# A change to a kernel

A Trainium2 kernel in raw Bass for eight cores. Each change is traced through the code before it is run; then its result is given, and at the end why.

## The inputs

From the reference program:

~~~python
D_MODEL = 1024
BATCH = 1
SEQ = 1024
DEPTH = 1
HEAD_DIM = 64
N_HEADS_A = 8
N_HEADS_B = 8
N_KV_B = 2
GQA_GROUP = N_HEADS_B // N_KV_B
D_A = N_HEADS_A * HEAD_DIM
D_B = N_HEADS_B * HEAD_DIM
D_KV_B = N_KV_B * HEAD_DIM
D_MIX = D_A + D_B
SPLITS = (D_A, 2 * D_A, 3 * D_A, 4 * D_A, 4 * D_A + D_B, 4 * D_A + D_B + D_KV_B, 4 * D_A + D_B + 2 * D_KV_B)
D_IN = 4 * D_A + 2 * D_B + 2 * D_KV_B
DIL_PATTERNS = ((128, 1), (512, 4), (2048, 16))
BLOCK = 128
GRID_W = 64
ROPE_THETA = 10000.0
N_BUCKETS = 32
MAX_DISTANCE = 1024
PLE_DIM = 256
EPS = 1e-6
NEG_INF = -1e30
kernel_name = "hybrid_dilated_gqa2drope_encoder_layer"
_drawn_inputs = setup_inputs
def setup_inputs(seed: int = 0) -> dict:
    key = jax.random.key(seed)
    ks = jax.random.split(key, 13)
    f32 = jnp.float32
    x = jax.random.normal(ks[0], (BATCH, SEQ, D_MODEL), f32)
    p = jax.random.normal(ks[1], (DEPTH, BATCH, SEQ, PLE_DIM), f32)
    ln_g = 1.0 + 0.02 * jax.random.normal(ks[2], (DEPTH, D_MODEL), f32)
    w_in = jax.random.normal(ks[3], (DEPTH, D_MODEL, D_IN), f32) * D_MODEL ** -0.5
    qn_a = 1.0 + 0.02 * jax.random.normal(ks[4], (DEPTH, HEAD_DIM), f32)
    kn_a = 1.0 + 0.02 * jax.random.normal(ks[5], (DEPTH, HEAD_DIM), f32)
    qn_b = 1.0 + 0.02 * jax.random.normal(ks[6], (DEPTH, HEAD_DIM), f32)
    kn_b = 1.0 + 0.02 * jax.random.normal(ks[7], (DEPTH, HEAD_DIM), f32)
    w_out = jax.random.normal(ks[8], (DEPTH, D_MIX, D_MODEL), f32) * D_MIX ** -0.5
    w_ple = jax.random.normal(ks[9], (DEPTH, PLE_DIM, D_MODEL), f32) * PLE_DIM ** -0.5
    w_pgate = jax.random.normal(ks[10], (DEPTH, D_MODEL, D_MODEL), f32) * D_MODEL ** -0.5
    rel_bias = 0.5 * jax.random.normal(ks[11], (N_BUCKETS, N_HEADS_A), f32)
    return {"x": x, "p": p, "ln_g": ln_g, "w_in": w_in, "qn_a": qn_a, "kn_a": kn_a,
            "qn_b": qn_b, "kn_b": kn_b, "w_out": w_out, "w_ple": w_ple,
            "w_pgate": w_pgate, "rel_bias": rel_bias}
def setup_inputs(seed=0):
    import zlib
    import numpy as np
    out = dict(_drawn_inputs(seed))
    spreads = {}
    factors = {'ln_g': 8.0,
     'qn_a': 8.0,
     'kn_a': 8.0,
     'qn_b': 8.0,
     'kn_b': 8.0,
     'rel_bias': 2.916,
     'p': 3.567,
     'w_ple': 3.582,
     'w_pgate': 5.101}
    for name, (base, spread) in spreads.items():
        noise = np.random.default_rng([zlib.crc32(name.encode()), seed]).standard_normal(out[name].shape)
        drawn = base * np.exp(spread * noise) if base else spread * noise
        out[name] = __import__('jax').numpy.asarray(drawn.astype(out[name].dtype))
    for name, factor in factors.items():
        out[name] = (out[name] * factor).astype(out[name].dtype)
    return out
~~~

## The kernel

This version passes the check below. Parts that the changes do not touch are left out, as marked.

~~~python
import math
from contextlib import ExitStack
import concourse.bass as bass
import numpy as np
from concourse import mybir
F32 = mybir.dt.float32
F32R = mybir.dt.float32r
ACT = mybir.ActivationFunctionType
ALU = mybir.AluOpType
AX = mybir.AxisListType
CORES = 8
P = 128
SEQ = 1024
D_MODEL = 1024
KT = D_MODEL // P
MT = SEQ // P
HD = 64
NA = NB = 8
NKV = 2
# ... lines 20 to 29 left out
PAD_A = TILES_A * P
# ... lines 31 to 46 left out
SLICES = []
# ... lines 48 to 53 left out
def kvb(k):
    return ("in", k, KVB, 256, MT // 2 * (k == KT - 1))
# ... lines 56 to 58 left out
for step in range(KT):
# ... lines 60 to 67 left out
S_VA = len(SLICES)
SLICES += [("in", k, VA, 512, TILES_A * (k == KT - 1)) for k in range(KT)]
V_LAST = 3
STEPS += [range(S_VA + k, S_VA + k + 1) for k in range(KT - V_LAST)]
S_OUT = len(SLICES)
# ... lines 73 to 82 left out
assert S_OUT > LO_RING and (LO_RING - HI_RING) % 2 == 0
LO_CELLS = LO_RING + PAIRS - RING_PAIRS
ACC1, ACC2, ACC3 = 0, 8, 14
ACC_OUT = 20
LATE = 30
def in_pair(n):
    return S_OUT - LO_RING + 2 * n + 1 if n < LO_ONLY else S_OUT - RING_PAIRS + n
def lo_cell(s):
    if s < S_OUT:
        return s % LO_RING
    n = (s - S_OUT) % PAIRS
    return in_pair(n) % LO_RING if n < RING_PAIRS else LO_RING + n - RING_PAIRS
def by_pool(s):
    return S_OUT <= s < S_OUT + PAIRS or SLICES[s][0] == "in" and SLICES[s][2] == KVB
# ... lines 97 to 107 left out
STATS = {0: (0, 1), 3: (1, 4), 5: (4, MT + 1)}
def stream_pieces():
    pieces = [("x", 0, -KT, KT + 512), ("w", 0, KA, 512), ("x", 0, 512, 512)]
    for s in range(1, S_OUT):
# ... lines 112 to 116 left out
def stream_place(what, index, c0):
    at = 0
    for piece in stream_pieces():
        if piece[:3] == (what, index, c0):
            return at, piece[3]
        at += P * piece[3]
def hybrid_layer(nc, stream, x_rows, pT, w_out, w_ple, w_pgate, rel_bias,
                 gains_c, ident_c, onehot_c, mask_c, cs_c, out):
    ctx = ExitStack()
    with ctx:
        def alloc(stack, name, shape, dt=F32):
            return stack.enter_context(nc.sbuf_tensor(name, shape, dt))
        def sem(name):
            return ctx.enter_context(nc.semaphore(name))
# ... lines 131 to 138 left out
        QBH = alloc(ctx, "QB_high", [P, NKV, NB // 2, P], F32R)
        QBL = alloc(ctx, "QB_low", [P, NKV, NB // 2, P], F32R)
        gates = alloc(ctx, "gates", [P, D_MODEL])
        x_n2 = alloc(ctx, "x_rows2", [P, D_MODEL])
# ... lines 143 to 153 left out
        with ExitStack() as st:
            KTB = alloc(st, "KTB", [P, NKV, SEQ], F32R)
# ... lines 156 to 162 left out
        with ExitStack() as st:
            VB = alloc(st, "VB", [P, MT, NKV, 2 * HD], F32R)
# ... lines 165 to 175 left out
        with ExitStack() as st:
            alloc(st, "raw_0", [P, 8, 512])
            rawKB = alloc(st, "rawKB", [P, MT, NKV, HD])
# ... lines 179 to 193 left out
        with ExitStack() as st:
            tab_k = alloc(st, "tab_k", [P, 4, MT, HD // 2])
        with ExitStack() as st:
            xo = alloc(st, "x_own", [P, D_MODEL])
        alloc(ctx, "place6", [P, D_MODEL])
        tab_q = alloc(ctx, "tab_q", [P, 4, HD // 2])
        cs = alloc(ctx, "cos_sin", [P, 2, MT, HD // 2])
        with ExitStack() as st:
            hT_in = alloc(st, "hT_loaded", [P, KT, 2 * SEQ + HD])
        with ExitStack() as st:
            hT = alloc(st, "hT", [P, KT, 2 * SEQ + HD], F32R)
        with ExitStack() as st:
            yT = alloc(st, "yT", [P, 2, KT, P], F32R)
            PT = alloc(st, "PT", [P, 2, MT, 2, P], F32R)
            U = alloc(st, "U", [P, BIASES, KEYS_A])
            ynat = alloc(st, "ynat", [P, D_MODEL])
            ysum = alloc(st, "y_sum", [P, 2, 4 * HD])
            OTc = alloc(st, "OT_parts", [P, 2, 2 * P])
            OTs = alloc(st, "OT", [P, 2, P])
            with ExitStack() as inner:
                late_ht_in = alloc(inner, "late_ht_loaded", [P, HT_PAIRS, 2, 512])
            late_ht = alloc(st, "late_ht", [P, HT_PAIRS, 2, 512], F32R)
# ... lines 216 to 221 stand in the diff
        rstd = small[:, 26:26 + MT + 1]
        ones = small[:, 35:36]
        negmax = small[:, 40:56]
        den = small[:, 56:72]
        rden = small[:, 72:88]
        ss = small[:, 96:160].rearrange("p (i h) -> p i h", h=8)
        ssk = small[:, 160:176].rearrange("p (m h) -> p m h", h=NKV)
        relb = small[0:N_BUCKETS, 176:184]
        ps = ctx.enter_context(nc.psum_tensor("ps", [P, 8, 512], F32))
        gain_set = sem("gain_set")
        ident_in = sem("ident_in")
        warm_set = sem("warm_set")
        bias_in = sem("bias_in")
        tables_in = sem("tables_in")
        x_in = [sem(f"x_in{k}") for k in range(KT)]
        xn_in = [sem(f"xn_in{i}") for i in range(ROW_BUFFERS)]
        xn_sq = sem("xn_sq")
        x_first = [sem(f"x_first{i}") for i in range(2)]
        relb_split, onehot_set = sem("relb_split"), sem("onehot_set")
        x_hi, x_lo = sem("x_hi"), sem("x_lo")
        w_in_s = [sem(f"w_in_s{i}") for i in range(LO_CELLS)]
        w_hi, w_lo_pool, w_lo_dve = sem("w_hi"), sem("w_lo_pool"), sem("w_lo_dve")
        w_used, acc_ready = sem("w_used"), sem("acc_ready")
        strip_mm, strip_add, strip_out = sem("strip_mm"), sem("strip_add"), sem("strip_out")
        u_in = [sem(f"u_in{i}") for i in range(BIASES)]
        dve, pool = sem("dve"), sem("pool")
        ones_set = sem("ones_set")
        stat_sum = sem("stat_sum")
        x_root, rstd_ready = sem("x_root"), sem("rstd_ready")
        raw_act, raw_dve = sem("raw_act"), sem("raw_dve")
        item_sq, item_red, item_root, item_norm = sem("item_sq"), sem("item_red"), sem("item_root"), sem("item_norm")
# ... lines 253 to 259 stand in the diff
        s_ready, max_done, exp_done = sem("s_ready"), sem("max_done"), sem("exp_done")
        t_ready, pt_hi, pv_done = sem("t_ready"), sem("pt_hi"), sem("pv_done")
        pt_lo = sem("pt_lo")
        ot_out, ot_done, y_ready = sem("ot_out"), sem("ot_done"), sem("y_ready")
        den_inv, gate_div, y_read, y_done = sem("den_inv"), sem("gate_div"), sem("y_read"), sem("y_done")
        yt_ready, yt_hi, yt_lo = sem("yt_ready"), sem("yt_hi"), sem("yt_lo")
        own_in, p_in, p_split = sem("own_in"), sem("p_in"), sem("p_split")
        xn_add, xn_t, xn_hi, xn_lo = sem("xn_add"), sem("xn_t"), sem("xn_hi"), sem("xn_lo")
        gate_ready = sem("gate_ready")
        sig_done, out_calc, out_dma = sem("sig_done"), sem("out_calc"), sem("out_dma")
        weights = {"out": w_out, "ple": w_ple, "pgate": w_pgate}
        def x_part(part, k, c0, c1):
            return hT[:, k, part * (SEQ + HD) + c0:part * (SEQ + HD) + c1]
        def x_raw(k, c0, c1):
            return hT_in[:, k, SEQ + HD + c0:SEQ + HD + c1]
        def late_place(n):
            return (n >= IN_HT) + (n >= IN_KB) + (n >= IN_VB) - 1
        def high(s):
            n, w = (s - S_OUT) % PAIRS, SLICES[s][3]
            if s < S_OUT:
# ... lines 280 to 285 left out
        def low(s):
            n, w = (s - S_OUT) % PAIRS, SLICES[s][3]
            if s < S_OUT or n < RING_PAIRS:
                return lo_ring[:, lo_cell(s), 0:w]
            return (late_ht, late_kb, late_vb)[late_place(n)][:, n - (IN_HT, IN_KB, IN_VB)[late_place(n)], 1, 0:w]
        def loaded(s):
            n, w = (s - S_OUT) % PAIRS, SLICES[s][3]
            if s < S_OUT or n < RING_PAIRS:
                return lo_ring_in[:, lo_cell(s), 0:w]
            return (late_ht_in, late_kb_in, late_vb_in)[late_place(n)][:, n - (IN_HT, IN_KB, IN_VB)[late_place(n)], 1, 0:w]
        def wait_used(eng, s):
            if SLICES[s][4]:
                eng.wait_ge(acc_ready, sum(q[4] for q in SLICES[:s + 1]))
            else:
                eng.wait_ge(w_used, sum(not q[4] for q in SLICES[:s + 1]))
        def wait_split(eng, s):
            eng.wait_ge(w_lo_pool if by_pool(s) else w_lo_dve, split_count(s))
        def high_free(eng, s):
            if HI_RING <= s < S_OUT:
                wait_used(eng, s - HI_RING)
        def low_free(eng, s):
            n = s - S_OUT
# ... lines 308 to 312 left out
            elif n < IN_KB:
                eng.wait_ge(acc_ready, ACC_OUT)
# ... lines 315 to 322 left out
            eng.wait_ge(w_in_s[lo_cell(s)], 16 * loads)
        N_ITEMS = 10
        def strip_bank(b):
            return ps[0:NA, 7 - b % 2, :]
        def item_bank(j):
            return ps[:, 7 - j % 2, :]
        def item_rows(i):
            return slice(0, HD if i == LAST_M else P)
        def stat_of(m):
            return slice(MT, MT + 1) if m == LAST_M else slice(m, m + 1)
        def item_sum_at(step):
            return SUM_STEP.index(step) if step in SUM_STEP else None
        def item_at(step):
            return ITEM_STEPS.index(step) if step in ITEM_STEPS else None
        def by_act(slices):
            return [s for s in slices if not by_pool(s)]
        def slices_of(step):
            if step < KT - 3:
                return by_act(STEPS[step + 2])
# ... lines 342 to 349 stand in the diff
            if i < TILES_A:
                n = P if i != TILES_A - 1 else LAST_A
                return [(bank[ROWS[g], :].rearrange("p (j n) -> p j n", n=P)[:, :, 0:n],
                         KTA[ROWS[g], g, :, i * P:i * P + n]) for g in range(2)]
            if i < 8:
                high = QAH if i == 6 else QBH
                return [(bank[ROWS[g], :].rearrange("p (j n) -> p j n", n=P), high[ROWS[r], g])
                        for g in range(2) for r in (g, 1 - g)]
            return [(bank[ROWS[g], :], KTB[ROWS[g], g, 512 * (i - 8):512 * (i - 8) + 512]) for g in range(NKV)]
        def item_lows(j):
            i = ITEM_ORDER[j]
            if i < TILES_A:
                return [(src, high, KTA[ROWS[1 - g], g, :, i * P:i * P + src.shape[2]])
                        for g, (src, high) in enumerate(item_highs(j))]
            if i < 8:
                low = QAL if i == 6 else QBL
                return [(src, high, low[ROWS[g], g]) for g, (src, high) in enumerate(item_highs(j)[::2])]
            return [(src, high, KTB[ROWS[1 - g], g, 512 * (i - 8):512 * (i - 8) + 512])
                    for g, (src, high) in enumerate(item_highs(j))]
# ... lines 369 to 375 left out
        def tiles_of(u):
            return TILES_A if u >= NB else MT
        def padded_of(u):
            if u < NB:
                return probs[:, u % 2 * SEQ:u % 2 * SEQ + SEQ]
            at = (u - NB) % 3 * PAD_A
            return probs[:, at:at + PAD_A]
# ... lines 383 to 385 left out
            return u - 2 if u < NB + 2 else u - 3
        def s_banks(u):
            b = 6 if u % 2 == 0 else 0
            return ps[:, b:b + 2, :].rearrange("p b n -> p (b n)")
        def t_tiles(u, b):
            return range(4 * b, min(4 * b + 4, tiles_of(u)))
        def pt_place(u, b, part):
            n = len(t_tiles(u, b))
            return (ps[:, 2 + b, 0:n * P].rearrange("p (t q) -> p t q", q=P), PT[:, u % 2, 4 * b:4 * b + n, part, :])
        OT_BANK = ps[:, 4, 0:2 * P]
        Y_BANK = ps[:, 5, :].rearrange("p (i d) -> p i d", d=2 * HD)
        def y_cols(g):
            c0 = D_MODEL // 2 + 256 * g if g < 2 else 256 * (g - 2)
            return slice(c0, c0 + 256)
        YT_PARTS = (((4, 5, 6, 7), 2), ((0, 1), 3), ((2, 3), 4))
        YT_BANKS = (6, 6, 1)
        OUT_BANKS = (7, 0)
        def yt_place(n, part):
# ... lines 404 to 410 stand in the diff
        def out_cols(n):
            c, c0, c1, _ = PARTS[n]
            return slice(512 * c + c0, 512 * c + c1)
        block = ctx.enter_context(nc.Block())
        @block.sync
        def _(sp):
            def piece(what, index, c0):
                at, n = stream_place(what, index, c0)
                return stream[at:at + P * n].rearrange("(p n) -> p n", n=n)
            def load_slice(s):
                w, k, c0, n, _ = SLICES[s]
                low_free(sp, s)
                rows = piece("w", s, c0) if w == "in" else weights[w][0, k * P:(k + 1) * P, c0:c0 + n]
                sp.dma_start(loaded(s), rows).then_inc(w_in_s[lo_cell(s)], 16)
            constants = [(ident[:, :], ident_c, ident_in), (relb, rel_bias, bias_in),
                         (onehot_in[:, :], onehot_c, bias_in), (strip_s[:, :], mask_c, bias_in)]
            constants += [(gains[:, 0:4].rearrange("p g d -> p (g d)"), gains_c.partition_broadcast(P), tables_in), (cs[:, :], cs_c, tables_in)]
            for s in range(S_GATES):
# ... lines 429 to 441 left out
            for dst, src, arrived in constants:
                sp.dma_start(dst, src).then_inc(arrived, 16)
            for s in range(STEPS[1].stop, S_OUT + 2):
# ... lines 445 to 447 left out
            for s in range(S_OUT + 2, S_OUT + 8):
# ... lines 449 to 451 left out
            def load_bias(h):
                if h >= BIASES:
                    sp.wait_ge(max_done, NB + h - BIASES + 1)
                at = f0 = 0
                for n, keys in STRIP_RUNS:
                    sp.dma_start(U[:, h % BIASES, f0:f0 + n * keys].rearrange("p (n k) -> p n k", k=keys),
                                 bass.AP(strip_t, h * STRIP + at, [[1, P], [keys + P - 1, n], [1, keys]]))\
                        .then_inc(u_in[h % BIASES], 16)
                    at += n * (keys + P - 1)
                    f0 += n * keys
            for s in range(S_OUT + 8, S_OUT + IN_KB):
# ... lines 463 to 467 left out
            for s in range(S_OUT + IN_KB, S_OUT + IN_VB):
                load_slice(s)
            load_bias(BIASES)
            for s in range(S_OUT + IN_VB, S_OUT + PAIRS):
# ... lines 472 to 474 left out
            for s in range(S_OUT + PAIRS, NS):
                load_slice(s)
            for n in range(len(PARTS)):
                sp.wait_ge(out_calc, n + 1)
                sp.dma_start(out[:, out_cols(n)], ofin[:, out_cols(n)]).then_inc(out_dma, 16)
            sp.wait_ge(out_dma, 16 * len(PARTS))
        @block.gpsimd
        def _(gp):
            n = [0]
            def link(ins):
                n[0] += 1
                ins.then_inc(pool, 1)
                gp.wait_ge(pool, n[0])
            gp.memset(msx, 1.0)
            gp.memset(ones, 1.0).then_inc(ones_set, 1)
            def zero_pad(j):
                if j < 2:
                    gp.wait_ge(t_ready, 2 * (NB - 2 + j) + 2)
                gp.memset(probs[:, j * PAD_A + KEYS_A:(j + 1) * PAD_A], 0.0).then_inc(pad_zero, 1)
            def split_slice(s):
                slice_in(gp, s)
                high_free(gp, s)
                link(gp.tensor_copy(high(s), loaded(s)))
                gp.tensor_tensor(low(s), loaded(s), high(s).bitcast(F32), ALU.subtract).then_inc(w_lo_pool, 1)
            def ot_add(u):
                gp.wait_ge(ot_out, u + 1)
                if u >= 2:
                    gp.wait_ge(y_ready, u - 1)
                gp.tensor_tensor(OTs[:, u % 2, :], OTc[:, u % 2, 0:P], OTc[:, u % 2, P:], ALU.add)\
                    .then_inc(ot_done, 1)
            def divide_gate(g):
                gt = gates[:, y_cols(g)].rearrange("p (i d) -> p i d", d=HD)
                gp.wait_ge(den_inv, g + 1)
                gp.wait_ge(gate_silu, 1)
                gp.tensor_tensor(gt, gt, rden[:, 4 * g:4 * g + 4].unsqueeze(2).broadcast_to([P, 4, HD]), ALU.mult)\
                    .then_inc(gate_div, 1)
            def gate_heads(g):
                gp.wait_ge(y_read, g + 1)
                gp.wait_ge(gate_div, g + 1)
                gp.tensor_tensor(ynat[:, y_cols(g)], ysum[:, g % 2, :], gates[:, y_cols(g)], ALU.mult)\
                    .then_inc(y_done, 1)
            def split_p():
                gp.wait_ge(p_in, 16)
                link(gp.tensor_copy(pTr[:, 0], pTs[:, :, :]))
                gp.tensor_tensor(pTr[:, 1], pTs[:, :, :], pTr[:, 0].bitcast(F32), ALU.subtract).then_inc(p_split, 1)
            for s in range(S_GATES, S_VA):
                if s == STEPS[2].stop:
                    gp.wait_ge(bias_in, 48)
# ... lines 523 to 529 stand in the diff
                if u == NB - 1:
                    zero_pad(0)
                if u >= 2:
                    ot_add(u - 2)
                if u % 4 == 3 and u >= 7:
                    gate_heads(u // 4 - 1)
                if u == NB - 1:
                    zero_pad(1)
                if u % 4 == 3 and u < UNITS - 1:
                    divide_gate(u // 4)
                if u == 0:
                    zero_pad(2)
                if u == 8:
                    split_p()
                if u in SPLIT_AT:
                    split_slice(S_OUT + SPLIT_AT[u])
            ot_add(UNITS - 2)
            divide_gate(UNITS // 4 - 1)
            ot_add(UNITS - 1)
            gate_heads(UNITS // 4 - 1)
        @block.scalar
        def _(act):
            def hi_slice(s):
                slice_in(act, s)
                high_free(act, s)
                act.activation(high(s), loaded(s), ACT.Copy).then_inc(w_hi, 1)
# ... lines 556 to 566 left out
            for s in range(S_GATES):
                _, k, col, _, _ = SLICES[s]
                if s == 0:
                    for c in range(2):
                        c0, c1 = 512 * c, 512 * c + 512
                        act.wait_ge(x_first[c], 16)
                        act.activation(x_part(0, 0, c0, c1), x_raw(0, c0, c1), ACT.Copy, scale=x_raw(0, -KT, 1 - KT))\
# ... lines 574 to 577 left out
                if col == KA:
                    act.wait_ge(gain_set, 1)
                    act.wait_ge(x_in[k], 16)
                    act.activation(x_part(0, k, 0, SEQ), x_raw(k, 0, SEQ), ACT.Copy, scale=gT[:, k:k + 1])\
# ... lines 582 to 590 left out
            for m in range(0, 8, 2):
                act.wait_ge(acc_ready, ACC1 + m + 1)
                act.activation(raw[:, m, :], ps[:, m, :], ACT.Copy).then_inc(raw_act, 1)
            def item_squares(j):
                i = ITEM_ORDER[j]
                act.wait_ge(raw_dve if i % 2 else raw_act, i // 2 + 1)
                if j >= 2:
                    act.wait_ge(item_red, j - 1)
                rows = item_rows(i)
                act.activation(sq[rows, j % 2, :], raw[rows, i, :], ACT.Square).then_inc(item_sq, 1)
            def item_rooted(j):
                i = ITEM_ORDER[j]
                rows = item_rows(i)
                act.wait_ge(item_red, j + 1)
                act.wait_ge(stat_sum, 3 if 4 <= i < TILES_A else 2 if 1 <= i < 4 else 1)
                act.activation(ss[rows, i, :], ss[rows, i, :], ACT.Sqrt,
                               bias=eps64[rows, stat_of(i if i < TILES_A else 0)]).then_inc(item_root, 1)
            def item_high(j):
                act.wait_ge(item_t, j + 1)
                if j == 8:
                    act.wait_ge(strip_out, 16)
                for src, dst in item_highs(j):
                    ins = act.activation(dst, src, ACT.Copy)
# ... lines 614 to 630 stand in the diff
                    act.activation(gates[:, 512 * c:512 * c + 512], ps[:, 4 + c, :], ACT.Copy,
                                   scale=rstd[:, 0:1]).then_inc(gate_done, 1)
            def kb_square():
                act.wait_ge(kb_raw, MT // 2)
                act.wait_ge(item_norm, ITEM_ORDER.index(7) + 1)
                act.activation(rope_tmp[:, :, :].rearrange("p t n -> p (t n)"),
                               rawKB[:, :, :, :].rearrange("p m h d -> p (m h d)"), ACT.Square).then_inc(kb_sq, 1)
            for step in range(2 * KT):
                if step < KT and item_sum_at(step - 1) is not None:
                    item_rooted(item_sum_at(step - 1))
                if step == 6:
# ... lines 642 to 653 stand in the diff
                    item_squares(item_sum_at(step + 1))
                for s in slices_of(step):
                    hi_slice(s)
                if item_at(step) is not None and step != KT - 1:
                    item_high(item_at(step))
                for m in SQUARES.get(step, ()):
                    square_rows(m)
                for m in SQUARES.get(step, ()):
                    if m + ROW_BUFFERS < MT:
                        load_rows(m + ROW_BUFFERS)
                if step == KT:
                    kb_square()
                if step == KT + 1:
                    act.wait_ge(kb_sum, 1)
                    act.activation(ssk, ssk, ACT.Sqrt).then_inc(kb_root, 1)
# ... lines 669 to 674 stand in the diff
                m = TILE_ORDER[i]
                act.wait_ge(acc_ready, ACC3 + i + 1)
                rows, src = slice(0, P), ps[:, m, :]
                if m == LAST_M:
                    act.activation(va_end[:, :], ps[HD:, m, :], ACT.Copy).then_inc(va_end_out, 1)
                    act.wait_ge(va_end_sum, 1)
                    rows, src = slice(0, HD), va_end[:, :]
                act.activation(VAT[rows, m, :, 0:HD], src.rearrange("p (h d) -> p h d", d=HD), ACT.Copy,
                               scale=rstd[rows, stat_of(m)]).then_inc(va_hi, 1)
            def exp(u):
                dilated = unit(u)[0]
                act.wait_ge(max_done, u + 1)
                if u >= 2 and not dilated:
                    act.wait_ge(t_ready, 2 * probs_before(u) + 2)
                e = probs_of(u)
                src = e if dilated else s_banks(u)
                act.activation(e, src, ACT.Exp, bias=negmax[:, u:u + 1], scale=-1.0, accum_out=den[:, u:u + 1])\
                    .then_inc(exp_done, 1)
            def pt_high(u, b):
# ... lines 694 to 696 left out
                src, dst = pt_place(u, b, 0)
                act.activation(dst, src, ACT.Copy).then_inc(pt_hi, 1)
            def ot_copy(u):
# ... lines 700 to 702 left out
                act.activation(OTc[:, u % 2, :], OT_BANK, ACT.Copy).then_inc(ot_out, 1)
            def yt_high(n):
                act.wait_ge(yt_ready, n + 1)
                src, dst = yt_place(n, 0)
                act.activation(dst, src, ACT.Copy).then_inc(yt_hi, 1)
# ... lines 708 to 727 left out
            for q in range(PAIRS, LATE):
                if q == PAIRS + 3:
                    yt_high(2)
                hi_slice(S_OUT + q)
            for c in range(2):
                act.wait_ge(xn_t, c + 1)
                act.activation(xnT[:, 0, 4 * c:4 * c + 4, :], ps[:, 2 + c, :].rearrange("p (j n) -> p j n", n=P),
                               ACT.Copy).then_inc(xn_hi, 1)
            for q in range(LATE, NS - S_OUT):
                hi_slice(S_OUT + q)
            for n in range(len(PARTS)):
# ... lines 739 to 741 left out
        def _(dv):
# ... lines 743 to 754 left out
            def tables():
# ... lines 756 to 759 left out
                for t, (tab, odd) in enumerate(((0, 0), (1, 1), (1, 0), (0, 1))):
                    dv.tensor_tensor(tab_q[:, t], cs[:, tab, 0], gains[:, 2, odd::2], ALU.mult)
                    ins = dv.tensor_tensor(tab_k[:, t], cs[:, tab],
                                           gains[:, 3, odd::2].unsqueeze(1).broadcast_to([P, MT, HD // 2]),
# ... lines 764 to 792 left out
            for m in range(1, 8, 2):
                dv.wait_ge(acc_ready, ACC1 + m + 1)
                if m == LAST_M:
                    link(dv.tensor_copy(raw[0:HD, m, :], ps[HD:, m, :]))
                    dv.tensor_tensor(raw[0:HD, m, :], ps[0:HD, m, :], raw[0:HD, m, :], ALU.add).then_inc(raw_dve, 1)
                elif m < 7:
                    dv.tensor_copy(raw[:, m, :], ps[:, m, :]).then_inc(raw_dve, 1)
                else:
                    dv.tensor_copy(raw[:, m, :].rearrange("p (j g d) -> p g j d", g=NKV, d=HD),
                                   ps[:, m, :].rearrange("p (g j d) -> p g j d", g=NKV, d=HD)).then_inc(raw_dve, 1)
# ... lines 803 to 827 left out
                    link(ins)
                    tmp = rope_tmp[:, :, 0:256].rearrange("p t (h d) -> p t h d", d=HD // 2)
                    ins = rope(r[:, :, 0::2], r[:, :, 1::2],
                               lambda t: tab_q[:, t].unsqueeze(1).broadcast_to([P, 8, HD // 2]),
                               tmp[:, 0], tmp[:, 1])
                ins.then_inc(item_norm, 1)
            def item_low(j):
                dv.wait_ge(item_hi, j + 1)
                for src, high, dst in item_lows(j):
                    ins = dv.tensor_tensor(dst, src, high.bitcast(F32), ALU.subtract)
                ins.then_inc(item_lo, 1)
            def strip_sum(b):
                n0, n1 = 512 * b, min(512 * b + 512, STRIP)
                dv.wait_ge(strip_mm, b + 1)
                dv.tensor_tensor(strip_s[:, n0:n1], strip_bank(b)[:, 0:n1 - n0], strip_s[:, n0:n1], ALU.add)\
                    .then_inc(strip_add, 1)
            def row_stats(c0, c1):
                dv.wait_ge(xn_sq, min(c1, MT))
                if c1 > MT:
# ... lines 847 to 856 stand in the diff
            def dense_key_sums():
                dv.wait_ge(kb_sq, 1)
                kb2 = rope_tmp[:, :, :].rearrange("p t n -> p (t n)").rearrange("p (i d) -> p i d", d=HD)
                link(dv.tensor_reduce(ssk.rearrange("p m h -> p (m h)"), kb2, AX.X, ALU.add))
                dv.tensor_tensor(ssk, ssk, eps64[:, 0:MT].unsqueeze(2).broadcast_to([P, MT, NKV]), ALU.add)\
                    .then_inc(kb_sum, 1)
            def dense_keys():
                kb = rawKB[:, :, :, :].rearrange("p m h d -> p (m h) d")
                dv.wait_ge(kb_root, 1)
                link(dv.reciprocal(ssk, ssk))
                link(dv.tensor_tensor(kb, kb, ssk.rearrange("p m h -> p (m h)").unsqueeze(2)
                                      .broadcast_to([P, MT * NKV, HD]), ALU.mult))
                tmp = rope_tmp[:, :, :].rearrange("p t (m h d) -> p t m h d", h=NKV, d=HD // 2)
                rope(rawKB[:, :, :, 0::2], rawKB[:, :, :, 1::2],
                     lambda t: tab_k[:, t].unsqueeze(2).broadcast_to([P, MT, NKV, HD // 2]),
                     tmp[:, 0], tmp[:, 1]).then_inc(kb_norm, 1)
            for step in range(2 * KT):
                if step < KT and item_sum_at(step - 1) is not None:
# ... lines 875 to 880 stand in the diff
                    dv.wait_ge(x_root, 1)
                    dv.reciprocal(rstd, rstd).then_inc(rstd_ready, 1)
                    dv.wait_ge(rstd_ready, 1)
# ... lines 884 to 907 stand in the diff
                    dense_key_sums()
                if step == KT + 1:
                    dense_keys()
            def va_low(i):
                m = TILE_ORDER[i]
                rows, src = slice(0, P), ps[:, m, :]
                if m == LAST_M:
                    dv.wait_ge(va_end_out, 1)
                    dv.tensor_tensor(va_end[:, :], ps[0:HD, m, :], va_end[:, :], ALU.add).then_inc(va_end_sum, 1)
                    rows, src = slice(0, HD), va_end[:, :]
                dv.wait_ge(va_hi, i + 1)
                dv.scalar_tensor_tensor(out=VAT[rows, m, :, HD:], in0=src.rearrange("p (h d) -> p h d", d=HD),
                                        scalar=rstd[rows, stat_of(m)], in1=VAT[rows, m, :, 0:HD].bitcast(F32),
                                        op0=ALU.mult, op1=ALU.subtract).then_inc(va_lo, 1)
            def largest(u):
                dilated, h, _, _ = unit(u)
                dv.wait_ge(s_ready, u + 1)
                if not dilated:
# ... lines 926 to 931 left out
                dv.tensor_tensor_reduce(out=probs_of(u), in0=s_banks(u)[:, 0:KEYS_A], in1=bias,
                                        scale=1.0, scalar=3e38, op0=ALU.add, op1=ALU.min,
                                        accum_out=negmax[:, u:u + 1]).then_inc(max_done, 1)
            def pt_low(u, b):
                dv.wait_ge(pt_hi, 2 * u + b + 1)
                src, dst = pt_place(u, b, 1)
                dv.tensor_tensor(dst, src, pt_place(u, b, 0)[1].bitcast(F32), ALU.subtract).then_inc(pt_lo, 1)
# ... lines 939 to 948 left out
            def yt_low(i):
                dv.wait_ge(yt_hi, i + 1)
                src, dst = yt_place(i, 1)
                dv.tensor_tensor(dst, src, yt_place(i, 0)[1].bitcast(F32), ALU.subtract).then_inc(yt_lo, 1)
# ... lines 953 to 975 left out
            def add_x(c):
                cols = slice(512 * c, 512 * c + 512)
                dv.wait_ge(acc_ready, ACC_OUT + c + 1)
                if c == 0:
                    dv.wait_ge(own_in, 16)
                dv.tensor_tensor(xnew[:, cols], ps[:, OUT_BANKS[c], :], xo[:, cols], ALU.add).then_inc(xn_add, 1)
            def xn_low():
                for c in range(2):
                    dv.wait_ge(xn_hi, c + 1)
                    dv.tensor_tensor(xnT[:, 1, 4 * c:4 * c + 4, :], ps[:, 2 + c, :].rearrange("p (j n) -> p j n", n=P),
                                     xnT[:, 0, 4 * c:4 * c + 4, :].bitcast(F32), ALU.subtract).then_inc(xn_lo, 1)
            for q in range(PAIRS, NS - S_OUT):
# ... lines 988 to 995 left out
                lo_slice(S_OUT + q)
            for i, (c, c0, c1, _) in enumerate(PARTS):
                cols = out_cols(i)
                dv.wait_ge(sig_done, i + 1)
                link(dv.tensor_tensor(sg[:, cols], ps[:, 4 + c, c0:c1], sg[:, cols], ALU.mult))
                dv.tensor_tensor(ofin[:, cols], sg[:, cols], xnew[:, cols], ALU.add).then_inc(out_calc, 1)
        @block.tensor
        def _(pe):
# ... lines 1004 to 1011 left out
            def project(s, tiles, bank0, used=True):
                _, k, _, w, done = SLICES[s]
                rhs = [high(s), low(s)]
                for m in tiles:
                    if w == 512:
                        dst, first, signal = ps[:, bank0 + m, :], k == 0, bool(done)
                    else:
                        dst = ps[:, m // 2, w * (m % 2):w * (m % 2) + w]
                        first, signal = k == 0 and m % 2 == 0, done and m % 2 == 1
                    if k == 0:
                        bank_free(s, bank0 + m if w == 512 else m // 2)
                    if w == 512 and m == LAST_M:
                        ins = product_last(dst, k, rhs, first, k == KT - 1)
                    else:
                        ins = product(dst, [x_part(part, k, m * P, (m + 1) * P) for part in range(2)],
                                      rhs, first, k == KT - 1, w != 512)
                    if signal:
                        ins.then_inc(acc_ready, 1)
                if used and not done:
                    ins.then_inc(w_used, 1)
            def bank_free(s, b):
                if s < S_GATES:
                    return
# ... lines 1035 to 1041 stand in the diff
            for _ in range(WARM_UP):
                pe.matmul(ps[:, 0, 0:WARM_COLS], gates[:, 0:P], gates[:, 0:WARM_COLS], start=True, stop=True)
            def first_slice(k):
                w_parts = [high(k), low(k)]
                for part_x, part_w in ((0, 0), (1, 0), (0, 1)):
                    for m in range(TILES_A):
                        if part_x + part_w == 0 and m % 4 == 0:
                            pe.wait_ge(x_hi, k + 2 if k else m // 4 + 1)
                            pe.wait_ge(w_hi, k + 1)
                        if part_x and m % 4 == 0:
                            pe.wait_ge(x_lo, k + 2 if k else m // 4 + 1)
                        if part_w and m == 0:
                            wait_split(pe, k)
                        if m < LAST_M:
                            pe.matmul(ps[:, m, :], x_part(part_x, k, m * P, (m + 1) * P), w_parts[part_w],
                                      start=k + part_x + part_w == 0, stop=False)
                product_last(ps[:, LAST_M, :], k, w_parts, k == 0, False)\
                    .then_inc(w_used, 1)
            for s in range(S_GATES):
# ... lines 1061 to 1081 left out
            def transpose_item(j):
# ... lines 1083 to 1091 left out
                for t in range(4):
                    if i < 8:
                        src = raw[item_rows(i), i, t * P:(t + 1) * P]
                    else:
                        src = rawKB[:, 4 * (i - 8) + t, :, :].rearrange("p h d -> p (h d)")
                    n = src.shape[0]
                    ins = pe.transpose(item_bank(j)[:, t * P:t * P + n], src, ident[0:n, 0:n])
# ... lines 1099 to 1117 left out
            for step in range(2 * KT):
                if item_at(step) is not None and step != KT + 4:
                    transpose_item(item_at(step))
                for s in STEPS[step] if step < len(STEPS) else ():
                    c0 = SLICES[s][2]
                    wait_split(pe, s)
                    if step == KT + 4:
                        project(s, range(3), 0, False)
                        transpose_item(item_at(step))
                        project(s, range(3, TILES_A), 0)
                        continue
                    project(s, range({KVB: MT, VA: TILES_A}.get(c0, 1)), {GA: 4, GB: 5}.get(c0, 0))
                    if s == STEPS[step][0] and step in STRIP_STEPS:
                        strip(STRIP_STEPS[step])
            def transpose_probs(u):
                pe.wait_ge(exp_done, u + 1)
                if u >= NB:
                    pe.wait_ge(pad_zero, min(u - NB + 2, 3))
                for b in range(2):
                    if u >= 1:
                        pe.wait_ge(pt_lo, 2 * (u - 1) + b + 1)
                    elif b == 0:
                        pe.wait_ge(va_lo, 5)
                    for kt in t_tiles(u, b):
                        ins = pe.transpose(ps[:, 2 + b, (kt % 4) * P:(kt % 4 + 1) * P],
                                           padded_of(u)[:, kt * P:(kt + 1) * P], ident[:, :])
                    ins.then_inc(t_ready, 1)
            def values(u):
                dilated, h, _, _ = unit(u)
# ... lines 1147 to 1152 stand in the diff
                    pe.wait_ge(va_zero, 1)
                for kt in range(tiles_of(u)):
                    v = VAT[:, kt, h, :] if dilated else VB[:, kt, h // 4, :]
                    ins = pe.matmul(OT_BANK, v, PT[:, u % 2, kt, :, :].rearrange("p t q -> p (t q)"),
                                    start=kt == 0, stop=kt == tiles_of(u) - 1)
                ins.then_inc(pv_done, 1)
            def transpose_mix(u):
                pe.wait_ge(ot_done, u + 1)
                if u % 4 == 0 and u:
                    pe.wait_ge(y_read, u // 4)
                pe.transpose(Y_BANK[:, u % 4, :], OTs[:, u % 2, :], ident[:, :]).then_inc(y_ready, 1)
            def transpose_y(n):
                blocks, groups = YT_PARTS[n]
                pe.wait_ge(y_done, groups)
                if n == 1:
                    pe.wait_ge(yt_lo, 1)
                if n == 2:
                    pe.wait_ge(max_done, UNITS)
                for j in blocks:
                    ins = pe.transpose(ps[:, YT_BANKS[n], (j % 4) * P:(j % 4 + 1) * P],
                                       ynat[:, j * P:(j + 1) * P], ident[:, :])
                ins.then_inc(yt_ready, 1)
            last = (S_OUT - 3, S_OUT - 2, S_OUT - 1)
# ... lines 1176 to 1189 left out
            def out_product():
                s = S_OUT + out_at[0]
# ... lines 1192 to 1198 left out
                ins = product(ps[:, OUT_BANKS[c], :], [yT[:, part, k, :] for part in range(2)],
                              [high(s), low(s)], k == 4, k == 3)
                ins.then_inc(acc_ready if SLICES[s][4] else w_used, 1)
# ... lines 1202 to 1229 left out
            def embed(c):
                for k in range(2):
                    s = S_PLE + 2 * c + k
                    wait_split(pe, s)
                    ins = product(ps[:, 4 + c, :], [pTr[:, part, k, :] for part in range(2)],
                                  [high(s), low(s)], k == 0, k == 1)
                    ins.then_inc(acc_ready if SLICES[s][4] else w_used, 1)
            def transpose_xnew(c):
                pe.wait_ge(xn_add, c + 1)
                for j in range(4):
                    ins = pe.transpose(ps[:, 2 + c, j * P:(j + 1) * P],
# ... lines 1241 to 1248 left out
            for n, (c, c0, c1, _) in enumerate(PARTS):
# ... lines 1250 to 1280 left out
def shape_constants(core):
# ... lines 1282 to 1292 left out
    return {"ident_c": np.eye(P, dtype=np.float32), "onehot_c": np.concatenate([onehot, onehot]),
            "mask_c": np.repeat(mask[None, :], NA, axis=0),
            "cs_c": np.stack([f(ang).astype(np.float32).reshape(MT, P, HD // 2).transpose(1, 0, 2)
# ... lines 1296 to 1312 left out
    for core in range(CORES):
# ... lines 1314 to 1327 left out
    for core in range(CORES):
        out[0, token_order(core)[:OWN]] = res.results[core]["out_d"]
    return out
~~~

## The check

Each version is built for the chip and then run in the instruction-level simulator with its race detector on. The run must end, and the outputs must be finite and agree with the reference within bounds. A version can fail by a data race, a semaphore race, a deadlock, NaN or inf, wrong values, a read of memory that it has not written, or a refusal by the build. The simulator fills memory that was never written with NaN and refuses most reads of bytes that still belong to an earlier tile. The race detector takes semaphore waits and drains, with what follows from them, as order. Queue order serves between TensorE's matmuls and transposes, except in the row-tile case below; on another engine it does not order a compute instruction's write after an earlier compute instruction's read, whatever the distance. It also counts as data races, when nothing orders them, two engines on one PSUM bank and 32-partition quadrant, reads included; two matmuls from different row tiles of one tiling mode into one bank and quadrant; and two Pool instructions in which different Q7 cores both read or both write the same 16 partitions, the cores being counted from each operand's start partition. A wait on an engine's compute instruction covers its earlier compute instructions. Most reads of SBUF or PSUM bytes last written under another tensor's name are refused, padding included.

## Change 1, to the kernel above

~~~diff
--- before.py
+++ after.py
@@ -216,6 +216,7 @@
             pTs = alloc(st, "pT_stage", [P, 2, P])
             pTr = alloc(st, "pT_split", [P, 2, 2, P], F32R)
         xn = x_n + [x_n2]
+        rawV = x_n2[:, :].rearrange("p (m c) -> p m c", c=NKV * HD)
         gT = small[:, 0:8]
         msx = small[:, 8:8 + MT + 1]
         eps64 = small[:, 17:17 + MT + 1]
@@ -253,7 +254,8 @@
         kb_sq, kb_sum, kb_root, kb_norm = sem("kb_sq"), sem("kb_sum"), sem("kb_root"), sem("kb_norm")
         gate_silu = sem("gate_silu")
         item_t, item_hi, item_lo = sem("item_t"), sem("item_hi"), sem("item_lo")
-        kb_raw, vb_hi, vb_lo, gate_done = sem("kb_raw"), sem("vb_hi"), sem("vb_lo"), sem("gate_done")
+        kb_raw, v_raw, gate_done = sem("kb_raw"), sem("v_raw"), sem("gate_done")
+        vb_hi, vb_lo = sem("vb_hi"), sem("vb_lo")
         va_end_out, va_end_sum = sem("va_end_out"), sem("va_end_sum")
         va_hi, va_lo = sem("va_hi"), sem("va_lo")
         low_zero, pad_zero, va_zero = sem("low_zero"), sem("pad_zero"), sem("va_zero")
@@ -342,8 +344,7 @@
             gates_7 = by_act(STEPS[KT - 1])
             if step < KT - 1:
                 return gates_7[:2] if step == KT - 3 else gates_7[2:] + [S_VA]
-            at = S_VA + step - KT + 2
-            return {KT + 3: (at, at + 1), KT + 4: (at + 1,)}.get(step, range(at, at + (step < KT + 3)))
+            return [S_VA + k for k in {KT - 1: (1,), KT: (2,), KT + 1: (3, 4), KT + 2: (5,), KT + 3: (6, 7)}.get(step, ())]
         ROWS = [slice(0, HD), slice(HD, P)]
         def item_highs(j):
             i, bank = ITEM_ORDER[j], item_bank(j)
@@ -404,7 +405,7 @@
             blocks = YT_PARTS[n][0]
             bank = ps[:, YT_BANKS[n], :].rearrange("p (j n) -> p j n", n=P)
             return bank[:, blocks[0] % 4:blocks[0] % 4 + len(blocks)], yT[:, part, blocks[0]:blocks[-1] + 1, :]
-        PARTS = ((0, 0, 512, 6), (1, 0, 256, 7), (1, 256, 512, 0))
+        PARTS = ((0, 0, 512, 6), (1, 0, 384, 7), (1, 384, 512, 0))
         def gate_bank(n):
             _, c0, c1, bank = PARTS[n]
             return ps[:, bank, 0:c1 - c0]
@@ -523,7 +524,7 @@
                     gp.tensor_copy(onehot[:, :], onehot_in[:, :]).then_inc(onehot_set, 1)
                 if by_pool(s):
                     split_slice(s)
-            wait_split(gp, S_OUT - 1)
+            gp.wait_ge(vb_lo, MT)
             for s in range(S_OUT, S_OUT + EARLY):
                 split_slice(s)
             for u in range(UNITS):
@@ -614,17 +615,17 @@
                 ins.then_inc(item_hi, 1)
             item_squares(0)
             item_squares(1)
-            def kv_out():
+            def keys_out():
                 for b in range(MT // 2):
                     act.wait_ge(acc_ready, ACC2 + b + 1)
                     kv = ps[:, b, :].rearrange("p (t c) -> p t c", t=2)
                     act.activation(rawKB[:, 2 * b:2 * b + 2, :, :].rearrange("p t h d -> p t (h d)"),
                                    kv[:, :, 0:NKV * HD], ACT.Copy).then_inc(kb_raw, 1)
-                    for t in range(2):
-                        m = 2 * b + t
-                        act.activation(VB[:, m, :, 0:HD],
-                                       kv[:, t, NKV * HD:].rearrange("p (h d) -> p h d", d=HD),
-                                       ACT.Copy, scale=rstd[:, m:m + 1]).then_inc(vb_hi, 1)
+            def vb_high():
+                act.wait_ge(v_raw, MT // 2)
+                for m in range(MT):
+                    act.activation(VB[:, m, :, 0:HD], rawV[:, m, :].rearrange("p (h d) -> p h d", d=HD),
+                                   ACT.Copy, scale=rstd[:, m:m + 1]).then_inc(vb_hi, 1)
             def gates_out():
                 for c in range(2):
                     act.wait_ge(acc_ready, ACC2 + 5 + c)
@@ -642,12 +643,12 @@
                     act.wait_ge(stat_sum, 3)
                     act.activation(rstd, msx, ACT.Sqrt).then_inc(x_root, 1)
                 if step == KT - 1:
+                    keys_out()
+                    item_high(item_at(step))
                     act.wait_ge(rstd_ready, 1)
-                    kv_out()
+                    gates_out()
                     item_rooted(6)
-                    item_high(item_at(step))
                     item_squares(7)
-                    gates_out()
                 if step == KT:
                     item_rooted(7)
                 if item_sum_at(step + 1) is not None and 0 < step < KT - 1:
@@ -669,6 +670,7 @@
                 if step == KT + 3:
                     act.wait_ge(gate_done, 2)
                     act.activation(gates[:, :], gates[:, :], ACT.Silu).then_inc(gate_silu, 1)
+                    vb_high()
                     act.wait_ge(ones_set, 1)
                     act.activation(small[:, 36:37], ones, ACT.Exp)
             def va_high(i):
@@ -847,10 +849,15 @@
                     link(dv.tensor_copy(msx[0:HD, MT:], msx[P - HD:, MT - 1:MT]))
                 link(dv.tensor_scalar(msx[:, c0:c1], msx[:, c0:c1], 1.0 / D_MODEL, EPS, ALU.mult, ALU.add))
                 dv.tensor_scalar(eps64[:, c0:c1], msx[:, c0:c1], HD * EPS, None, ALU.mult).then_inc(stat_sum, 1)
+            def values_out():
+                for b in range(MT // 2):
+                    dv.wait_ge(kb_raw, b + 1)
+                    kv = ps[:, b, :].rearrange("p (t c) -> p t c", t=2)
+                    dv.tensor_copy(rawV[:, 2 * b:2 * b + 2, :], kv[:, :, NKV * HD:]).then_inc(v_raw, 1)
             def vb_low():
                 for m in range(MT):
-                    dv.wait_ge(vb_hi, 2 * (m // 2) + 2)
-                    src = ps[:, m // 2, :].rearrange("p (t g h d) -> p t g h d", t=2, g=2, d=HD)[:, m % 2, 1]
+                    dv.wait_ge(vb_hi, m + 1)
+                    src = rawV[:, m, :].rearrange("p (h d) -> p h d", d=HD)
                     dv.scalar_tensor_tensor(out=VB[:, m, :, HD:], in0=src, scalar=rstd[:, m:m + 1],
                                             in1=VB[:, m, :, 0:HD].bitcast(F32), op0=ALU.mult,
                                             op1=ALU.subtract).then_inc(vb_lo, 1)
@@ -875,6 +882,8 @@
                     item_normed(item_sum_at(step - 1))
                 if step == KT:
                     item_normed(7)
+                if step == KT - 1:
+                    values_out()
                 if item_sum_at(step) is not None and step < KT:
                     item_sums(item_sum_at(step))
                 if step == 6:
@@ -884,24 +893,25 @@
                 if step in STRIP_STEPS and step < 3:
                     strip_sum(STRIP_STEPS[step])
                 if step == KT - 1:
-                    vb_low()
+                    item_low(item_at(step))
                     item_normed(6)
-                    item_low(item_at(step))
                 for s in slices_of(step):
                     lo_slice(s)
                 if step == 3:
                     strip_sum(STRIP_STEPS[step])
                 if step == KT - 1:
                     item_sums(7)
+                if step == KT + 3:
+                    vb_low()
                 if step == 0:
                     row_stats(*STATS[step])
                     bias_table()
                     tables()
+                if item_at(step) is not None and step != KT - 1:
+                    item_low(item_at(step))
                 if step == KT + 5:
                     dv.wait_ge(item_t, N_ITEMS)
                     dv.memset(VAT[HD:, LAST_M].bitcast(F32), 0.0).then_inc(va_zero, 1)
-                if item_at(step) is not None and step != KT - 1:
-                    item_low(item_at(step))
                 if step in STATS and step:
                     row_stats(*STATS[step])
                 if step == KT:
@@ -1035,7 +1045,7 @@
                 if s < S_VA:
                     pe.wait_ge(raw_dve if b % 2 else raw_act, b // 2 + 1)
                 elif b < 4:
-                    pe.wait_ge(vb_lo, 2 * b + 2)
+                    pe.wait_ge(v_raw, b + 1)
                 else:
                     pe.wait_ge(gate_done, b - 3)
             pe.wait_ge(warm_set, 1)
@@ -1147,6 +1157,7 @@
                 pe.wait_ge(pt_lo, 2 * u + 2)
                 if u == 0:
                     pe.wait_ge(va_lo, TILES_A)
+                    pe.wait_ge(vb_lo, MT)
                 if u >= 1:
                     pe.wait_ge(ot_out, u)
                 if u == NB:
~~~

### Trace

1. The hunks in order.
 - `rawV` becomes a `[P, MT, 128]` view of `x_n2`.
 - Semaphore `v_raw` is added; `vb_hi` and `vb_lo` stay.
 - `slices_of` gets a new table for VA slices.
 - `PARTS` changes from 256/256 to 384/128 in the second half.
 - Pool's wait before the out slices becomes `vb_lo >= MT`.
 - ACT: `kv_out` splits into `keys_out` and `vb_high`; step KT-1 is reordered and `vb_high` runs after Silu at KT+3.
 - DVE: `values_out` is added at KT-1, `vb_low` moves to KT+3 and reads `rawV`, and `item_low` changes place.
 - PE: `bank_free` waits on `v_raw`, and `values(0)` adds `vb_lo`.

2. Shapes and legality. `values_out` copies `kv[:, :, 128:]`, `[P,2,128]` fp32 from PSUM, into `rawV[:, 2b:2b+2, :]`, `[P,2,128]`, on DVE, with one PSUM input. MT*128 = 1024 equals D_MODEL, so the view fits. `vb_high` maps `[P,128]` to `[P,2,64]`, the shape of `VB[:, m, :, 0:HD]`. `vb_low` has `rawV`, `VB` and the pointer `rstd`, all from partition 0, so the quadrant warning of the Trainium skill (VectorE page) is not met. Legal. No storage is added.

3. Are the bytes of `x_n2` free at step 7? They are a row buffer filled by DMA and squared on ACT. DVE at step 5 runs `row_stats(4, 9)`, which waits `xn_sq >= min(9, 8) = 8`, so all eight squares are complete before `values_out`. Each square consumes its row, so no row load is outstanding. `x_n2` is allocated on `ctx` and never freed, so no other printed name lies on its bytes, and `rawV` is a view under the same name. Closed, except that a hidden line might view it too.

4. `rawV` written, then read. DVE increments `v_raw` four times. ACT waits `v_raw >= MT // 2 = 4`, then gives `vb_hi` 1..8. DVE waits `vb_hi >= m + 1`; for m=0 this is 1, which already follows v_raw = 4, so DVE's own read-after-write goes through a semaphore. For m=7 it is 8. VB high halves are covered by the same wait. `rstd` on ACT follows `act.wait_ge(rstd_ready, 1)` at step 7, before step 11.

5. PSUM banks 0..3. ACT `keys_out` reads bank b after acc_ready 8+b+1; DVE reads bank b after `kb_raw >= b+1`, so while ACT may be on b+1 the banks differ. PE's first VA slice writes bank b after `v_raw >= b + 1`, which covers the DVE read and, through kb_raw, the ACT read. Banks 4 and 5 still wait `gate_done`. No bank is touched by two engines unordered.

6. Does moving `keys_out` ahead of `rstd_ready` lose an order for `rawKB`? ACT at step 6 already waited `stat_sum >= 3`, covering DVE through the step 5 statistics, and `item_rooted` waits on `item_red`. The write goes to `rawKB`, past the place-holder `raw_0`. What lay there before is in left-out lines. `keys_out` also waits acc_ready 9..12 from PE. It uses no `rstd`. No printed access to those bytes remains open.

7. Is there a cycle at step 7? DVE: `item_normed(item_sum_at(6))`, `values_out`, sums, `item_low(item_at(7))`, `item_normed(6)`. ACT: `keys_out`, `item_high(item_at(7))`, `gates_out`, `item_rooted(6)`, `item_squares(7)`. `item_low` now precedes `item_normed(6)`; that would hang if the item at step 7 were item 6.
 ITEM_STEPS is left out. In the old order `vb_low` on DVE preceded `item_normed(6)` and waited on KVB's four banks, while PE transposes its step 7 item before that step's slices. Were KVB's last slice in step 7, item 6 there would have hung the old order, so the item is likely an earlier one. The placement of that slice is hidden too, but normalising item 6 at step 7 and item 7 at step 8 agrees with transposes in later steps.

8. With an earlier item the chain runs. PE transposes it from a norm made before `values_out`, then projects step 7 with slices split at steps 5 and 6. acc_ready reaches 12, then 14. `keys_out`, `item_high`, `item_low` and `gates_out` go on. `item_rooted(6)` needs `item_red` 7, which DVE issues before `item_normed(6)`. `item_sums(7)` follows `item_squares(7)`. No wait points backwards.

9. VA table. Old: step 7: 1; 8: 2; 9: 3; 10: 4; 11: 5, 6; 12: 7. New: 7: 1; 8: 2; 9: 3, 4; 10: 5; 11: 6, 7. The order is still ascending, so `split_count` matches, and ACT and DVE share the table.
 Early splits wait for `s - HI_RING`. At step 9, slice 4 needs S_VA+4-HI_RING. PE at step 9 uses S_VA+1, and S_VA was already split three steps' worth ahead at step 6, so the ring holds several slices. At step 11, slice 7 with a ring of 4 needs S_VA+3, which PE uses at step 11. `HI_RING` itself is left out; no cycle appears in these steps for 4 or more.

10. Step 11. ACT: slices 6 and 7, `item_high(item_at(11))` if any, Silu after `gate_done`, `vb_high`. DVE: lo_slice 6 and 7, `vb_low`, then `item_low`. `vb_low` waits on ACT, which waits on PE's transpose; that transpose needs norms and bank releases of earlier items, not this `item_low`. No loop. At step 13, `item_low` now precedes the VAT memset; it waits only on `item_hi`, and `va_zero` is used first at u == NB. Closed.

11. Pool. The removed wait covered the DVE split of S_OUT-1 = S_VA+7. DVE performs that at step 11 before `vb_low`, and `vb_lo >= 8` covers earlier DVE instructions, so the order is kept. `vb_lo` itself needs no later Pool work.

12. VB consumers. Previously `bank_free` implied VB was complete; now `values(0)` waits `vb_lo >= MT` itself, and later units follow in PE order. `vb_lo` counts to 8, and its increments come from DVE alone. VB is written later than before, so earlier holders of its bytes are further away.

13. `PARTS`. 0..384 and 384..512 tile the second half without gap, fit one bank at 512 fp32, and feed `out_cols`, `gate_bank` and the final loops through the same tuple. Three parts remain, so `sig_done`, `out_calc` and `out_dma` counts hold. The matmul loop at the end is partly left out; its header takes c0 and c1 from the tuple.

14. Weighing: the riskiest new access is `values_out` overwriting `x_n2`, closed by `dv.wait_ge(xn_sq, min(c1, MT))`; next is the reordered `item_low`, resting on the unseen ITEM_STEPS. No fault follows from the printed lines, so a pass is forecast, with a hang at step 7 as the main residue.

Verdict before the run: it passes the check (chance of passing: 80 in 100).

### Result

The version passed the check. It also gave the right result on a Trainium2 chip.

## Why change 1 passed

A near version failed with a data race:

~~~text
PsumBankConflict: PSUM bank conflict (core 0): DVE READ(ps) and the earlier Activation READ(ps) both use PSUM bank 0, partitions 0-31, and nothing orders them: the earlier instruction is Activation instruction #98 and engine DVE is only synchronized with Activation instructions through #97.
Prior Instruction I-712 : ACT Activation wait:S[acc_ready]>=9 out=[dt.float32@rawKB_set:[[1024, 128], [1, 256]]] in=[dt.float32@ps_set:[[4096, 128], [256, 2], [1, 128]], 0, 1, 0] func=ActivationFunctionType.Copy  update:S[kb_raw]++1
[cut]
~~~

From that version to this one:

~~~diff
--- before.py
+++ after.py
@@ -852,5 +852,5 @@
             def values_out():
                 for b in range(MT // 2):
-                    dv.wait_ge(acc_ready, ACC2 + b + 1)
+                    dv.wait_ge(kb_raw, b + 1)
                     kv = ps[:, b, :].rearrange("p (t c) -> p t c", t=2)
                     dv.tensor_copy(rawV[:, 2 * b:2 * b + 2, :], kv[:, :, NKV * HD:]).then_inc(v_raw, 1)
@@ -1046,5 +1046,4 @@
                     pe.wait_ge(raw_dve if b % 2 else raw_act, b // 2 + 1)
                 elif b < 4:
-                    pe.wait_ge(kb_raw, b + 1)
                     pe.wait_ge(v_raw, b + 1)
                 else:
~~~

The easiest place to break is PSUM banks 0 to 3 at step `KT - 1`. Two engines now evacuate the same bank: ACT's `keys_out` reads the key columns and DVE's `values_out` reads the value columns. The columns differ, but the check counts two reads by different engines on one bank and quadrant as a conflict, and the Trainium skill's PSUM page reports the same on the chip, reads against reads included.

`dv.wait_ge(kb_raw, b + 1)` keeps it right: DVE touches bank b only after ACT's copy of bank b has completed, while ACT may go on to the next bank.

The near version waited `dv.wait_ge(acc_ready, ACC2 + b + 1)` there. That orders DVE after PE only. ACT's I-712 waits `S[acc_ready]>=9`, which is `ACC2 + b + 1` at b = 0 with ACC2 = 8, so both reads were released by one increment. The message names bank 0, partitions 0-31, and DVE synchronized with ACT only through #97 while the earlier read is #98.

PE's `pe.wait_ge(v_raw, b + 1)` alone now suffices before the VA product, since `v_raw` follows `kb_raw`; the dropped `kb_raw` wait became redundant.

The trace in hindsight. The forecast was right. Step 5 decided it: it found that DVE follows `kb_raw` bank by bank and that `v_raw` carries ACT's read on to PE.

Step 9 is false in "already split three steps' worth ahead at step 6": S_VA is split at step 6 and first used at step 8, since `STEPS` puts the VA slices after step `KT - 1`, so it is split two steps ahead of its use.

Steps 3, 6, 7, 9 and 13 rested partly on left-out lines: row loads, the `rawKB` bytes, `ITEM_STEPS`, `HI_RING` and the final product. The pass settles these doubts for the simulator, and the chip result was right.

To carry over. When a PSUM evacuation is split between two engines, check that the second reader of each bank waits on the first reader's completion, not only on the matmul, even when their columns are disjoint. Then check that the next matmul's wait covers both readers.
